# A change to a kernel

A Trainium2 kernel in raw Bass. Each change is traced through the code before it is run; then its result is given, and at the end why.

## The inputs

From the reference program:

~~~python
D_MODEL = 1024
BATCH = 1
SEQ = 256
DEPTH = 2
GRID_W = 64
CTX_LEN = 256
HEAD_DIM = 64
A_Q_HEADS = 6
A_KV_HEADS = 2
B_HEADS = 6
C_GROUPS = 4
C_WIDTH = C_GROUPS * HEAD_DIM
A_Q_W = A_Q_HEADS * HEAD_DIM
A_KV_W = A_KV_HEADS * HEAD_DIM
B_W = B_HEADS * HEAD_DIM
Q_W = A_Q_W + B_W
KV_W = 2 * A_KV_W + 2 * B_W
MIX_W = A_Q_W + B_W + C_WIDTH
PROJ_W = Q_W + KV_W + 3 * C_WIDTH
PROJ_SPLIT = (A_Q_W, Q_W, Q_W + KV_W, Q_W + KV_W + C_WIDTH, Q_W + KV_W + 2 * C_WIDTH)
KV_SPLIT = (A_KV_W, 2 * A_KV_W, 2 * A_KV_W + B_W)
Q_BLOCK = 128
WIN_R = 8
WIN_C = 16
ROPE_FREQS = HEAD_DIM // 4
ROPE_THETA = 10000.0
CONV_W = 3
FFN_DIM = 2816
N_MOD = 9
EPS = 1e-6
SSD_D_INNER = D_MODEL
SSD_HEADDIM = 64
SSD_HEADS = SSD_D_INNER // SSD_HEADDIM
SSD_GROUPS = 2
SSD_STATE = 128
SSD_CONV = 5
SSD_CHUNK = 128
MLSTM_D = D_MODEL
MLSTM_HEADS = 8
MLSTM_HEADDIM = MLSTM_D // MLSTM_HEADS
MLSTM_CHUNK = 128
GLA_HEADS = 4
GLA_DK = D_MODEL // 2
GLA_DV = D_MODEL
GLA_RANK = 16
GLA_TAU = 16.0
def setup_inputs(seed=0):
    out = dict(first_inputs(seed))
    for name, value in second_inputs(seed + 1).items():
        if name != "x":
            out[name + "_2"] = value
    return out
def setup_inputs(seed=0):
    import zlib
    import numpy as np
    out = dict(_drawn_inputs(seed))
    spreads = {}
    factors = {'qk_g': 7.938, 'rpb': 8.0, 'ab_ig_bias_2': 8.0}
    for name, (base, spread) in spreads.items():
        noise = np.random.default_rng([zlib.crc32(name.encode()), seed]).standard_normal(out[name].shape)
        drawn = base * np.exp(spread * noise) if base else spread * noise
        out[name] = jnp.asarray(drawn.astype(out[name].dtype))
    for name, factor in factors.items():
        out[name] = (out[name] * factor).astype(out[name].dtype)
    return out
~~~

## The kernel

This version passes the check below. Parts that the changes do not touch are left out, as marked.

~~~python
import math
from contextlib import ExitStack, contextmanager
import concourse.bass as bass
import numpy as np
from concourse import mybir
F32 = mybir.dt.float32
LN_EXP = "natural_log_exp_and_others"
F32R = mybir.dt.float32r
ACT = mybir.ActivationFunctionType
ALU = mybir.AluOpType
AX_X = mybir.AxisListType.X
ds = bass.ds
P = 128
D = 1024
KD = D // P
S = 256
T2 = 2 * S
ST = S // P
DEPTH = 2
HD = 64
GRID_W, WIN_R, WIN_C = 64, 8, 16
ROWS = S // GRID_W
A_HEADS, A_KV, B_HEADS = 6, 2, 6
# ... lines 24 to 30 left out
SSD_HEADS, SSD_GROUPS, SSD_CONV = 16, 2, 5
# ... lines 32 to 34 left out
RING = 2
ARENA = 20240
SLOT = 4096
ADA_COLS = 384
ADA_FIRST = 6
HALF = SLOT // 2
CONSTS = ["ident", "ones", "half_ones", "upto", "from_", "mask_upto", "mask_from", "rot", "swap",
          "gla_upto", "gla_from"]
def constants():
# ... lines 44 to 58 left out
    half = (np.arange(P) // 16) % 2
# ... lines 60 to 73 left out
    key = np.arange(S) % GRID_W
# ... lines 75 to 81 left out
CONST_W = len(CONSTS) * P + 3 * S
class Signal:
    def __init__(self, sem):
        self.sem = sem
        self.base = 0
    def at(self, n):
        return self.base + n
    def passed(self, n):
        self.base += n
class Chain:
    def __init__(self, sem):
        self.sem = sem
        self.n = 0
    def link(self, eng, ins):
        ins.then_inc(self.sem, 1)
        self.n += 1
        eng.wait_ge(self.sem, self.n)
def turns(eng, n, period, body, first=0, most=None):
# ... lines 100 to 107 left out
        for turn in range(full):
# ... lines 109 to 112 left out
def two_blocks(nc, a, out, stop=None):
    ctx = ExitStack()
    with ctx:
# ... lines 116 to 122 left out
        def signal(name):
            return Signal(ctx.enter_context(nc.semaphore(name)))
        def chain(name):
            return Chain(ctx.enter_context(nc.semaphore(name)))
# ... lines 127 to 137 left out
        const = sb("const", [P, CONST_W])
        ps = ctx.enter_context(nc.psum_tensor("ps", [P, 8, BANK], F32))
# ... lines 140 to 146 left out
        ident, ones = mat("ident"), mat("ones")
        class Arena:
            def __init__(self, start=0):
                self.at = start
            def take(self, *shape):
# ... lines 152 to 154 left out
                assert self.at <= ARENA, self.at
                if len(shape) == 2:
                    v = v.rearrange("p (a b) -> p a b", a=shape[0])
# ... lines 158 to 167 stand in the diff
                   ("ab_conv_b", a["ab_conv_b_2"].rearrange("l (r p) -> (l r) p", p=P)),
                   ("ssd_norm", a["ab_ssd_norm_2"].rearrange("l (r p) -> (l r) p", p=P)),
                   ("mlstm_norm", a["ab_mlstm_norm_2"].rearrange("l (r p) -> (l r) p", p=P)),
# ... lines 171 to 174 left out
        col_at, pieces, n_rows = {}, [], 0
# ... lines 176 to 183 left out
        row_tiles = [min(P, n_rows - P * t) for t in range((n_rows + P - 1) // P)]
        cols = sb("cols", [P, n_rows])
        head_gain = sb("head_gain", [P, DEPTH * 2])
        d_skip = sb("d_skip", [P, KD])
        gate_bias = sb("gate_bias", [P, 64])
        a_log = sb("a_log", [P, 2 * SSD_HEADS])
        mod = sb("mod", [P, DEPTH, N_MOD * KD, 2])
        pre_scale = sb("pre_scale", [P, KD, 2])
        post_scale = sb("post_scale", [P, KD, 2])
        rstd = sb("rstd", [P, T2])
# ... lines 194 to 200 stand in the diff
        high = signal("high_parts_done")
        split = signal("granules_split")
        prod = signal("products_done")
        band_load = signal("bands_loaded")
        flip_load = signal("flip_loaded")
        act_free = signal("act_evacuated")
        dve_free = signal("dve_evacuated")
        gate_done = signal("gate_done")
        loaded = signal("inputs_loaded")
        stored = signal("stored")
        pe_step, act_step, dve_step, pool_step = (signal(f"{e}_step") for e in ("pe", "act", "dve", "pool"))
        aux = signal("second_dve_step")
        sum_ready, h_squared, h_updated, h_updated2, h_scaled, u_high, u_ready, gains = (signal(n) for n in (
            "norm_sum_ready", "h_squared", "h_updated_by_vector", "h_updated_by_gpsimd", "h_scaled",
            "input_high_parts", "input_ready", "gains_ready"))
        conv_done = signal("pair_convolved")
        ahead_high = signal("weights_high_ahead")
# ... lines 218 to 223 stand in the diff
        class Weights:
            def __init__(self, n, loads, parts=1, count=None, split=True, looped=True, first=0):
                self.first = first
                self.n, self.loads, self.parts, self.split = n, loads, parts, split
# ... lines 228 to 233 left out
        def column_tiles(w, k, width):
            v = w.rearrange("(k p) c -> p k c", p=P)
            def loads(i, slot):
                to = ring[slot][:, 0:k * width].rearrange("p (k c) -> p k c", k=k)
                return [(to, v[:, :, ds(i * width, width)])]
            return loads
# ... lines 240 to 259 left out
        plan = {}
        order = []
        def planned(key, weights):
            plan[key] = weights
            order.append(key)
        def row_tiles_of(w, k):
            v = w.rearrange("(k p) c -> p k c", p=P)
            def loads(i, slot):
                n = min(4, k - 4 * i)
                return [(ring[slot][:, 0:n * D].rearrange("p (k c) -> p k c", k=n), v[:, 4 * i:4 * i + n, :])]
# ... lines 270 to 276 stand in the diff
                    planned(("in", l), Weights(len(IN_SPANS), listed_tiles(a["w_in"][l], IN_SPANS), count=granules(IN_SPANS)))
                    planned(("o", l), Weights(2, column_tiles(a["w_o"][l], KD, 512)))
                planned(("up", l, f), Weights(KF // 2, pair_tiles(a["ffn_wi"][l, f], FFN, 256), parts=2))
                planned(("down", l, f), Weights((KF + 3) // 4, row_tiles_of(a["ffn_wo"][l, f], KF), count=[2] * 5 + [1], first=KF // 2 % RING))
# ... lines 281 to 292 left out
        def load(sp, w, i, slot):
            for to, fr in w.loads(i, slot):
                sp.dma_start(to, fr).then_inc(ready[slot].sem, 16)
        def stream(sp, key):
# ... lines 297 to 299 left out
            if w.looped:
                def next_tile(turn, k):
                    sp.wait_ge(gone.sem, gone.at((turn * RING + k + 1) * w.count[0]))
                    load(sp, w, (turn + 1) * RING + k, k)
                turns(sp, max(w.n - RING, 0), RING, next_tile)
            else:
                for i in range(RING, w.n):
                    sp.wait_ge(gone.sem, gone.at(int(done[i - RING + 1])))
                    load(sp, w, i, w.slot(i))
            at = order.index(key) + 1
            if at < len(order):
                following = plan[order[at]]
                last = {i: max(w.same_slot(following.slot(i), w.n)) for i in range(RING)}
                for i in sorted(range(RING), key=last.get):
                    sp.wait_ge(gone.sem, gone.at(int(done[last[i] + 1])))
                    load(sp, following, i, following.slot(i))
        def split_high(act, key, g, slot, tile_turn, raw, shape_of, b):
            tile_loaded(act, key, tile_turn, slot)
            act.wait_ge(prod.sem, prod.at(g - 1))
            act.activation(shape_of(wh[b]), raw, ACT.Copy).then_inc(high.sem, 1)
        def split_low(dve, g, raw, shape_of, b):
            dve.wait_ge(high.sem, high.at(g + 1))
            dve.tensor_tensor(shape_of(wl[b]), raw, shape_of(wh[b]), ALU.subtract).then_inc(split.sem, 1)
        def multiply(pe, to, terms, start=True, stop=True, before=None):
            for n, ((sh, sl), (mh, ml)) in enumerate(terms):
                if before is not None:
                    before(pe, n)
                last = n == len(terms) - 1
# ... lines 328 to 335 left out
        def tile_loaded(pe, key, turn, k):
            w = plan[key]
            if w.looped:
                pe.wait_ge(ready[k].sem, ready[k].at((turn + 1) * 16 * w.parts))
            else:
                i = turn * RING + k
                n = sum(parts_of(w, j) for j in w.same_slot(w.slot(i), i + 1))
                pe.wait_ge(ready[w.slot(i)].sem, ready[w.slot(i)].at(16 * n))
        def stage_done(key, times=1):
            w = plan[key]
            prod.passed(times * sum(w.count))
            if w.split:
                high.passed(times * sum(w.count))
                split.passed(times * sum(w.count))
            for k in range(RING):
                ready[k].passed(times * 16 * sum(parts_of(w, i) for i in w.same_slot(k, w.n)))
        @contextmanager
        def after(key):
            stage_done(key)
            yield
            stage_done(key, -1)
# ... lines 357 to 428 stand in the diff
                last = pe.matmul(ps[q:q + 32, bank, 0:ADA_COLS], act_c[:, kk, :], weights[:, kk, :], start=(kk < 4), stop=(kk >= 4))
            return last
        def ada_columns(pe, bank, rows):
            for m in range(ADA_COLS // P):
                last = pe.matmul(ps[:, bank, 2 * m:2 * m + 2], rows[:, m * P:(m + 1) * P], pick[:, :], start=True, stop=True)
            return last
        def ada_take(dve, bank, chunk):
            n = ADA_COLS // P
# ... lines 437 to 483 stand in the diff
            def __init__(self, tiles):
                self.tiles, self.n = tiles, len(tiles)
                layer, tile = tiles[0]
                self.chunk = layer * N_MOD * KD + tile * (ADA_COLS // P)
            def load(self, act, layer, tile):
                v = a["w_ada"][layer].rearrange("(k p) c -> p k c", p=P)
                act.dma_start(ada_slot, v[:, :, ds(tile * ADA_COLS, ADA_COLS)]).then_inc(ada_loaded.sem, 16)
            def has(self, g):
                return not isinstance(g, int) or g < self.n
            def scalar(self, act, g):
                if not self.has(g):
                    return
                act.wait_ge(ada_multiplied.sem, ada_multiplied.at(g + 1))
                act.activation(ada_row, ps[:, self.ROW_BANK, 0:ADA_COLS], ACT.Copy).then_inc(ada_copied.sem, 1)
# ... lines 498 to 502 left out
            def rows(self, pe, g):
                if self.has(g):
                    pe.wait_ge(ada_loaded.sem, ada_loaded.at(16 * (g + 1)))
                    ada_rows(pe, self.ROW_BANK, ada_slot).then_inc(ada_multiplied.sem, 1)
            def columns(self, pe, g):
                if self.has(g):
                    pe.wait_ge(ada_copied.sem, ada_copied.at(g + 1))
                    pe.wait_ge(ada_taken.sem, ada_taken.at(g))
                    ada_columns(pe, self.COLUMN_BANK, ada_row).then_inc(ada_turned.sem, 1)
            def vector(self, dve, g):
                if self.has(g):
                    dve.wait_ge(ada_turned.sem, ada_turned.at(g + 1))
                    ada_take(dve, self.COLUMN_BANK, self.chunk + g * (ADA_COLS // P)).then_inc(ada_taken.sem, 1)
# ... lines 516 to 519 left out
        class Norm:
            def __init__(self, T, scale, shift=None, scales=None, n_scales=0, post=None):
                self.T, self.scale, self.shift, self.scales, self.n_scales = T, scale, shift, scales, n_scales
                self.post = post
                self.n_s = T // S
                mem = Arena()
                self.sq, self.scaled = mem.take(KD, T), mem.take(KD, T)
                self.parts = [(k, s, slice(s * S, (s + 1) * S)) for k in range(KD) for s in range(self.n_s)]
# ... lines 528 to 549 stand in the diff
                        ins = act.activation(uh[:, k, t], self.scaled[:, k, t], ACT.Copy)
                    else:
                        ins = act.activation(uh[:, k, t], self.scaled[:, k, t], ACT.Identity, bias=self.shift(k, s))
                    ins.then_inc(u_high.sem, 1)
# ... lines 554 to 561 stand in the diff
                last.then_inc(sum_ready.sem, 1)
            def vector(self, dve, low_of):
                if self.post is not None:
                    self.post.vector(dve, lambda: low_of(0))
                    low_of(1)
# ... lines 567 to 577 stand in the diff
                                                 in1=rstd[:, t], op0=ALU.mult, op1=ALU.mult).then_inc(h_scaled.sem, 1)
                    if n >= lag:
                        k, s, t = self.parts[n - lag]
                        dve.wait_ge(u_high.sem, u_high.at(n - lag + 1))
# ... lines 582 to 589 left out
            def gpsimd(self, pool):
                if self.post is not None:
                    self.post.gpsimd(pool)
# ... lines 593 to 600 stand in the diff
                if self.post is not None:
                    self.post.done()
        def norm1(l, i, gi, T=T2, post=None):
# ... lines 604 to 612 left out
        def norm2(i, which, post=None):
            return Norm(S, lambda k, s: col("norm_g_2", (i * 4 + which) * KD + k), post=post)
        class Residual:
            def __init__(self, T, scale, scales=None, n_scales=0):
                self.T, self.scale, self.scales, self.n_scales = T, scale, scales, n_scales
                self.n_s = T // S
                mem = Arena()
                self.sq, self.part, self.y0 = mem.take(KD, T), mem.take(KD, T), mem.take(T)
                self.order = [*range(1, KD), 0]
            def scalar(self, act, between=lambda: None):
                T = self.T
                act.preload_act_table_set(LN_EXP)
                for k in self.order:
                    if k == 0:
                        act.wait_ge(dve_step.sem, dve_step.at(1))
                    act.activation(self.sq[:, k, :], ps[:, k, 0:T] if k else self.y0, ACT.Square).then_inc(act_step.sem, 1)
# ... lines 629 to 631 left out
                act.activation(rstd[:, 0:T], rstd[:, 0:T], ACT.Exp, scale=-0.5).then_inc(act_step.sem, 1)
            def tensor(self, pe):
                pe.wait_ge(dve_step.sem, dve_step.at(1))
                for n, k in enumerate(self.order):
                    pe.wait_ge(act_step.sem, act_step.at(n + 1))
                    last = pe.matmul(ps[:, 0, 0:self.T], ones, self.sq[:, k, :], start=(n == 0), stop=(n == KD - 1))
                last.then_inc(pe_step.sem, 1)
            def vector(self, dve, between=lambda: None):
# ... lines 640 to 646 left out
                for k in range(KD):
                    for s in range(n_s):
                        t = slice(s * S, (s + 1) * S)
                        dve.scalar_tensor_tensor(out=self.part[:, k, t], in0=ps[:, k, t] if k else self.y0[:, t], scalar=self.scale(k, s),
                                                 in1=rstd[:, t], op0=ALU.mult, op1=ALU.mult).then_inc(dve_step.sem, 1)
# ... lines 652 to 665 left out
        def residual1(l, i, gi, weight, T=T2):
# ... lines 667 to 679 left out
                def _(act):
                    r.scalar(act)
                @block.tensor
                def _(pe):
                    r.tensor(pe)
                @block.vector
                def _(dve):
                    r.vector(dve)
                @block.gpsimd
                def _(pool):
                    r.gpsimd(pool)
# ... lines 691 to 697 left out
        class Down:
# ... lines 699 to 706 left out
            def weights_high(self, act, g):
                tile_loaded(act, self.key, g // 2 // RING, (g // 2) % RING)
                act.wait_ge(prod.sem, prod.at(g - 1))
# ... lines 710 to 718 left out
            def input_high(self, act, g):
                with after(self.up_key):
                    if g < 2:
                        act.wait_ge(prod.sem, prod.at(0))
                    act.wait_ge(dve_free.sem, dve_free.at(2 * g + 2))
                    of, to_h, _ = self.inputs(g)
                    act.activation(to_h, of, ACT.Copy).then_inc(high.sem, 1)
# ... lines 726 to 744 left out
            def tensor(self, pe):
# ... lines 746 to 748 left out
                with after(self.up_key):
                    for g in range(self.n):
                        pe.wait_ge(split.sem, split.at(g + 1))
                        _, xh, xl = self.inputs(g)
                        for kk in range(2):
                            for j in (6, 7, 0, 1, 4, 5, 2, 3):
# ... lines 755 to 758 left out
                                last = multiply(pe, ps[:, j, 0:self.T], [((wh[g % 2][:, c], wl[g % 2][:, c]), (xh[:, kk, :], xl[:, kk, :]))],
# ... lines 760 to 770 left out
        def split_pairs(key, act=None, dve=None):
            def high_of(turn, k):
                raw, shaped = pair_granule(k)
                split_high(act, key, turn * 4 + k, k // 2, turn, raw, shaped, k % 2)
            def low_of(turn, k):
                raw, shaped = pair_granule(k)
                split_low(dve, turn * 4 + k, raw, shaped, k % 2)
            return high_of if act is not None else low_of
        def pair_products(pe, key, norm, free, ada=None):
            pairs = 4 if ada is None else 2
            def granule(turn, k):
# ... lines 782 to 788 left out
                for part in range(2):
                    last = multiply(pe, ps[:, 2 * (k % pairs) + part, 0:T],
# ... lines 791 to 796 left out
        def ahead(turn, k, lead=2):
            return (turn, k + lead) if k + lead < 4 else (turn + 1, k + lead - 4)
        def ffn1(l, f, norm, bands_of=None, ada=None):
# ... lines 800 to 803 left out
            with stage() as block:
                @block.sync
                def _(sp):
                    stream(sp, key)
                    down.sync(sp)
                @block.tensor
                def _(pe):
                    norm.tensor(pe)
                    pair_products(pe, key, norm, dve_free, ada)
                    down.tensor(pe)
                @block.scalar
                def _(act):
                    high_of = split_pairs(key, act=act)
# ... lines 817 to 835 left out
                def _(dve):
                    low_of = split_pairs(key, dve=dve)
# ... lines 838 to 854 left out
                def _(pool):
                    norm.gpsimd(pool)
                    if bands_of is not None:
                        load_bands(pool, bands_of)
# ... lines 859 to 869 left out
        class Wide:
# ... lines 871 to 882 left out
            def tensor(self, pe):
                for g in range(self.n):
# ... lines 885 to 887 left out
                    for m in range(self.G):
                        c = slice(m * P, (m + 1) * P)
                        last = multiply(pe, ps[:, g * self.G + m, 0:self.T],
# ... lines 891 to 896 left out
                def _(sp):
                    stream(sp, w.key)
                @block.scalar
                def _(act):
                    for g in range(w.n):
                        w.high(act, g)
                @block.vector
                def _(dve):
                    for g in range(w.n):
                        w.low(dve, g)
                @block.tensor
                def _(pe):
                    w.tensor(pe)
            stage_done(w.key)
        def listed(key, spans, items, norm, beside=None):
# ... lines 912 to 930 left out
                def _(sp):
                    stream(sp, key)
# ... lines 933 to 968 left out
                def _(dve):
                    def split_one(g):
                        split_low(dve, g, *granule(g), g % 2)
                    norm.vector(dve, split_one)
                    steps(split_one, lambda g: take(dve, 1, dve_free, g), beside.vector(dve) if beside else lambda g: None)
                @block.gpsimd
                def _(pool):
                    norm.gpsimd(pool)
# ... lines 977 to 980 left out
        def chunk_item(tile, m, t0, t1, to, scale=1.0):
# ... lines 982 to 985 left out
        def token_item(tile, c0, n, tiles, to, scale=1.0):
# ... lines 987 to 1013 left out
        bias = Arena(ARENA - B_HEADS * ST * S).take(B_HEADS, ST, S)
# ... lines 1015 to 1018 left out
            pool.dma_start(flip, a["const"][:, CONST_W:CONST_W + P]).then_inc(flip_load.sem, 16)
# ... lines 1020 to 1038 left out
                def _(pe):
                    for hh in range(B_HEADS):
                        pe.matmul(ps[:, hh, :], flip, bands[:, hh, :], start=True, stop=True).then_inc(pe_step.sem, 1)
                @block.vector
                def _(dve):
                    for hh in range(B_HEADS):
                        dve.wait_ge(pe_step.sem, pe_step.at(hh + 1))
                        dve.tensor_tensor(bias[:, hh], ps[:, hh, :].rearrange("p (t k) -> p t k", t=ST),
                                          window.unsqueeze(1).broadcast_to([P, ST, S]), ALU.add)
# ... lines 1048 to 1257 left out
                def _(pe):
                    for t in range(ST):
                        for half in range(2):
                            g = 2 * t + half
                            for m in range(4):
                                tr = pe.transpose(ps[:, g, m * P:(m + 1) * P], h[:, 4 * half + m, t * P:(t + 1) * P], ident)
                            tr.then_inc(pe_step.sem, 1)
                @block.vector
                def _(dve):
                    for g in range(2 * ST):
                        dve.wait_ge(pe_step.sem, pe_step.at(g + 1))
                        dve.tensor_copy(tokens[:, g // 2, (g % 2) * 512:(g % 2 + 1) * 512], ps[:, g, :]).then_inc(dve_step.sem, 1)
                @block.sync
                def _(sp):
                    for t in range(ST):
                        sp.wait_ge(dve_step.sem, dve_step.at(2 * t + 2))
                        sp.dma_start(out[0, t * P:(t + 1) * P, :], tokens[:, t, :]).then_inc(stored.sem, 16)
                    sp.wait_ge(stored.sem, stored.at(16 * ST))
# ... lines 1276 to 1284 left out
                def _(sp):
                    stream(sp, key)
                    down.sync(sp)
                @block.tensor
                def _(pe):
                    norm.tensor(pe)
                    pair_products(pe, key, norm, dve_free)
                    down.tensor(pe)
# ... lines 1293 to 1358 left out
                def _(pool):
                    norm.gpsimd(pool)
# ... lines 1361 to 1384 left out
                def _(sp):
                    stream(sp, key)
# ... lines 1387 to 1555 left out
                def _(act):
                    act.preload_act_table_set(LN_EXP)
                    link = lambda ins: act_chain.link(act, ins)
                    act.activation(a_log[:, :], a_log[:, :], ACT.Exp).then_inc(act_step.sem, 1)
                    act.wait_ge(dve_step.sem, dve_step.at(1))
                    link(act.activation(soft, gate_x, ACT.Abs))
                    link(act.activation(soft, soft, ACT.Exp, scale=-1.0))
                    act.activation(soft, soft, ACT.Ln, bias=ones[:, 0:1]).then_inc(act_step.sem, 1)
# ... lines 1564 to 1946 left out
        def gla_prepare():
            with stage() as block:
                @block.sync
                def _(sp):
                    sp.dma_start(w2[0:GLA_RANK], a["c_gate_w2_2"][0].rearrange("i r c -> r i c")).then_inc(loaded.sem, 16)
                @block.gpsimd
                def _(pool):
                    pool_chain.link(pool, pool.memset(restart, 1.0))
                    pool.memset(restart[:, 0, 0::GLA_CHUNK], 0.0).then_inc(pool_step.sem, 1)
                    pool.memset(restart[:, 1, GLA_CHUNK - 1::GLA_CHUNK], 0.0).then_inc(pool_step.sem, 1)
                    pool.wait_ge(pool_step.sem, pool_step.at(2))
# ... lines 1958 to 1980 left out
                def _(act):
# ... lines 1982 to 1984 left out
                    act.activation(low_t[0:GLA_RANK].rearrange("p a b -> p (a b)"), ps[0:GLA_RANK, 0, :], ACT.Copy).then_inc(act_step.sem, 1)
                    for d in range(2):
# ... lines 1987 to 1989 left out
                        act.activation(eb[:, d], eb[:, d], ACT.Ln, bias=ones[:, 0:1]).then_inc(act_step.sem, 1)
                    for d in range(2):
# ... lines 1992 to 1995 left out
                        act.activation(qin[:, d], la[:, d], ACT.Exp, scale=1.0 / GLA_TAU).then_inc(act_step.sem, 1)
# ... lines 1997 to 2034 left out
        def gla():
# ... lines 2036 to 2041 left out
            with stage() as block:
# ... lines 2043 to 2085 left out
                def _(act):
                    for hh in range(GLA_HEADS):
                        act.wait_ge(output.sem, output.at(hh + 1))
                        act.activation(u32[:, 2 * hh:2 * hh + 2, :], ps[:, 5, :].rearrange("p (a b) -> p a b", a=2), ACT.Copy).then_inc(act_step.sem, 1)
# ... lines 2090 to 2108 left out
                                    dve.wait_ge(dve_step.sem, dve_step.at(8 * hh + 2 + 2 * (n - 1) + d + 1))
                                    dve.scalar_tensor_tensor(out=gst[:, d, n, :], in0=gst[:, d, n - 1, :], scalar=dec[:, d, hh, c:c + 1],
                                                             in1=new, op0=ALU.mult, op1=ALU.add).then_inc(dve_step.sem, 1)
            pe_step.passed(2 * GLA_HEADS)
# ... lines 2113 to 2119 stand in the diff
            T = S if l == DEPTH - 1 else T2
            before = residual1(l - 1, 6, 5, 0.5) if l else None
            program += [lambda l=l, r=before: ffn1(l, 0, norm1(l, 0, 0, post=r), l, adas.get((l, 0))),
# ... lines 2123 to 2125 left out
                        lambda l=l, T=T: ffn1(l, 1, norm1(l, 6, 4, T, residual1(l, 3, 3, 1.0, T)),
                                               ada=adas.get((l, 1)))]
# ... lines 2128 to 2136 left out
        for step in program[:stop]:
# ... lines 2138 to 2161 left out
~~~

## The check

Each version is built for the chip and then run in the instruction-level simulator with its race detector on. The run must end, and the outputs must be finite and agree with the reference within bounds. A version can fail by a data race, a semaphore race, a deadlock, NaN or inf, wrong values, a read of memory that it has not written, or a refusal by the build. The simulator fills memory that was never written with NaN and refuses most reads of bytes that still belong to an earlier tile.

## Change 1, to the kernel above

~~~diff
--- before.py
+++ after.py
@@ -158,10 +158,10 @@
                 if len(shape) == 3:
                     v = v.rearrange("p (a b c) -> p a b c", a=shape[0], b=shape[1])
                 return v
-        vectors = [("b_ada", a["b_ada"].rearrange("l (r p) -> (l r) p", p=P)),
-                   ("c", a["c"].rearrange("l (r p) -> (l r) p", p=P)),
+        vectors = [("c", a["c"].rearrange("l (r p) -> (l r) p", p=P)),
                    ("c_ctx", a["c_ctx"].rearrange("(r p) -> r p", p=P)),
                    ("norm_g", a["norm_g"].rearrange("l i (r p) -> (l i r) p", p=P)),
+                   ("b_ada", a["b_ada"].rearrange("l (r p) -> (l r) p", p=P)),
                    ("conv_w", a["conv_w"].rearrange("l i (r p) -> (l i r) p", p=P)),
                    ("norm_g_2", a["norm_g_2"].rearrange("l i (r p) -> (l i r) p", p=P)),
                    ("ab_conv_w", a["ab_conv_w_2"].rearrange("l i (r p) -> (l i r) p", p=P)),
@@ -194,7 +194,6 @@
         eps = sb("eps", [P, 1])
         act_c = sb("act_c", [P, KD, 32])
         pick = sb("pick", [P, 2])
-        mod_rows = Arena(12288).take(2, ADA_COLS)
         def col(name, i, n=1):
             return cols[:, col_at[name] + i:col_at[name] + i + n]
         ready = [signal(f"slot{i}_loaded") for i in range(RING)]
@@ -218,6 +217,9 @@
         gelu_done = signal("gelu_done")
         ada_loaded, ada_multiplied, ada_copied, ada_turned, ada_taken = (signal(n) for n in (
             "ada_tile_loaded", "ada_tile_multiplied", "ada_rows_copied", "ada_columns_made", "ada_columns_taken"))
+        first_loaded, pick_loaded, tokens_loaded, const_loaded, gain_loaded, x_squared, x_summed = (signal(n) for n in (
+            "first_vectors_loaded", "pick_loaded", "tokens_loaded", "const_loaded", "gains_loaded", "x_squared", "x_summed"))
+        ada_ready = [signal(f"ada_tile{i}_loaded") for i in range(ADA_FIRST)]
         act_chain, dve_chain, pool_chain = chain("act_chain"), chain("dve_chain"), chain("pool_chain")
         def stage():
             return nc.Block(no_gpsimd_drain=True)
@@ -270,7 +272,6 @@
             return loads
         def granules(spans):
             return [(sum(n for _, n in span) + 255) // 256 for span in spans]
-        planned("ada", Weights(ADA_FIRST, column_tiles(a["w_ada"][0], KD, ADA_COLS), split=False))
         for l in range(DEPTH):
             for f in range(2):
                 if f == 1:
@@ -357,72 +358,146 @@
         def slot_view(k, n_k, width):
             return ring[k][:, 0:n_k * width].rearrange("p (k c) -> p k c", k=n_k)
         def setup():
+            first_key = order[0]
             mem = Arena()
+            tiles = [slot_view(i, KD, ADA_COLS) for i in range(RING)] + [mem.take(KD, ADA_COLS) for _ in range(ADA_FIRST - RING)]
+            mod_rows = mem.take(2, ADA_COLS)
             rows = mem.take(len(row_tiles), P)
             tokens = mem.take(2 * ST, D)
-            groups = len(row_tiles) + KD
-            n_loads = 1 + 1 + len(pieces) + 2 * ST + 4 + 4
+            sq = mem.take(4, T2)
+            w_ada = a["w_ada"][0].rearrange("(k p) c -> p k c", p=P)
+            EARLY = 2
+            early, late = ([p_ for p_ in pieces if (p_[1] < EARLY) == now] for now in (True, False))
+            groups = EARLY + KD + len(row_tiles) - EARLY
+            bank_of = lambda g: 4 + g % 3
+            SQUARES = {2: (0, 1), 3: (2, 3, 4), 4: (5, 6, 7)}
+            TOKENS = {0: (0, 1, 2), 1: (3, 4, 5), 2: (6, 7)}
             with stage() as block:
                 @block.sync
                 def _(sp):
-                    sp.dma_start(const[:, :], a["const"][:, 0:CONST_W]).then_inc(loaded.sem, 16)
-                    sp.dma_start(pick[:, :], a["const"][:, CONST_W + P:CONST_W + P + 2]).then_inc(loaded.sem, 16)
-                    for v, t, r, m in pieces:
-                        sp.dma_start(rows[r:r + m, t, :], v).then_inc(loaded.sem, 16)
-                    for t in range(ST):
-                        sp.dma_start(tokens[:, t, :], a["x"][0, t * P:(t + 1) * P, :]).then_inc(loaded.sem, 16)
-                        sp.dma_start(tokens[:, ST + t, :], a["ctx"][0, t * P:(t + 1) * P, :]).then_inc(loaded.sem, 16)
-                    for half in range(2):
-                        sp.dma_start(head_gain[half * HD:(half + 1) * HD, :],
-                                     a["qk_g"].rearrange("l i d -> d (l i)"),
-                                     allow_slow_non_contiguous=True).then_inc(loaded.sem, 16)
-                        sp.dma_start(d_skip[half * HD:(half + 1) * HD, :],
-                                     bass.AP(a["ab_d_skip_2"].tensor, half, [[0, HD], [2, KD]]),
-                                     allow_slow_non_contiguous=True).then_inc(loaded.sem, 16)
-                    for v, at, n in ((a["ab_dt_bias_2"], 0, 32), (a["ab_ig_bias_2"], 32, 16), (a["ab_fg_bias_2"], 48, 16)):
-                        sp.dma_start(gate_bias[:, at:at + n], bass.AP(v.tensor, 0, [[0, P], [1, n]])).then_inc(loaded.sem, 16)
-                    sp.dma_start(a_log[:, :], bass.AP(a["ab_a_log_2"].tensor, 0, [[0, P], [1, 32]])).then_inc(loaded.sem, 16)
+                    sp.dma_start(const[:, 0:P], a["const"][:, 0:P]).then_inc(first_loaded.sem, 16)
+                    for v, t, r, m in early:
+                        sp.dma_start(rows[r:r + m, t, :], v).then_inc(first_loaded.sem, 16)
+                    for i in range(ADA_FIRST):
+                        sp.dma_start(tiles[i], w_ada[:, :, i * ADA_COLS:(i + 1) * ADA_COLS]).then_inc(ada_ready[i].sem, 16)
                     for i in range(RING):
-                        load(sp, plan[order[0]], i, i)
-                @block.tensor
-                def _(pe):
-                    pe.wait_ge(loaded.sem, loaded.at(16 * n_loads))
-                    for t, m in enumerate(row_tiles):
-                        pe.transpose(ps[:, t % 8, 0:m], rows[0:m, t, :], ident[0:m, 0:m]).then_inc(prod.sem, 1)
-                    for j in range(KD):
-                        g = len(row_tiles) + j
-                        if g >= 8:
-                            pe.wait_ge(dve_free.sem, dve_free.at(g - 7))
-                        for t in range(2 * ST):
-                            last = pe.transpose(ps[:, g % 8, t * P:(t + 1) * P], tokens[:, t, j * P:(j + 1) * P], ident)
-                        last.then_inc(prod.sem, 1)
+                        sp.wait_ge(ada_multiplied.sem, ada_multiplied.at(i + 1))
+                        load(sp, plan[first_key], i, i)
                 @block.gpsimd
                 def _(pool):
                     pool.memset(act_c[:, :, :], 0.0).then_inc(pool_step.sem, 1)
+                    pool.dma_start(pick[:, :], a["const"][:, CONST_W + P:CONST_W + P + 2]).then_inc(pick_loaded.sem, 16)
+                    for v, t, r, m in late:
+                        pool.dma_start(rows[r:r + m, t, :], v).then_inc(loaded.sem, 16)
+                @block.tensor
+                def _(pe):
+                    def turned(g):
+                        if g >= 3:
+                            pe.wait_ge(dve_free.sem, dve_free.at(g - 2))
+                    def columns(i):
+                        pe.wait_ge(ada_copied.sem, ada_copied.at(i + 1))
+                        if i >= 2:
+                            pe.wait_ge(ada_taken.sem, ada_taken.at(i))
+                        ada_columns(pe, 2 + i % 2, mod_rows[:, i % 2, :]).then_inc(ada_turned.sem, 1)
+                    pe.wait_ge(first_loaded.sem, first_loaded.at(16 * (1 + len(early))))
+                    for t in range(EARLY):
+                        pe.transpose(ps[:, bank_of(t), 0:P], rows[:, t, :], ident).then_inc(prod.sem, 1)
+                    pe.wait_ge(act_free.sem, act_free.at(2))
+                    pe.wait_ge(pick_loaded.sem, pick_loaded.at(16))
+                    for i in range(ADA_FIRST):
+                        pe.wait_ge(ada_ready[i].sem, ada_ready[i].at(16))
+                        if i >= 2:
+                            pe.wait_ge(ada_copied.sem, ada_copied.at(i - 1))
+                        ada_rows(pe, i % 2, tiles[i]).then_inc(ada_multiplied.sem, 1)
+                        if i >= 1:
+                            columns(i - 1)
+                        for j in TOKENS.get(i, ()):
+                            g = EARLY + j
+                            if j == 0:
+                                pe.wait_ge(tokens_loaded.sem, tokens_loaded.at(16 * 2 * ST))
+                            turned(g)
+                            for t in range(2 * ST):
+                                last = pe.transpose(ps[:, bank_of(g), t * P:(t + 1) * P], tokens[:, t, j * P:(j + 1) * P], ident)
+                            last.then_inc(prod.sem, 1)
+                        for k in SQUARES.get(i, ()):
+                            if k == 0:
+                                pe.wait_ge(const_loaded.sem, const_loaded.at(16))
+                            pe.wait_ge(x_squared.sem, x_squared.at(k + 1))
+                            pe.matmul(ps[:, 7, :], ones, sq[:, k % 4, :], start=(k == 0), stop=(k == KD - 1)).then_inc(x_summed.sem, 1)
+                    columns(ADA_FIRST - 1)
+                    pe.wait_ge(loaded.sem, loaded.at(16 * len(late)))
+                    for t in range(EARLY, len(row_tiles)):
+                        g, m = KD + t, row_tiles[t]
+                        turned(g)
+                        pe.transpose(ps[:, bank_of(g), 0:m], rows[0:m, t, :], ident[0:m, 0:m]).then_inc(prod.sem, 1)
                 @block.vector
                 def _(dve):
                     dve.memset(eps[:, :], EPS).then_inc(ada_taken.sem, 1)
-                    for t, m in enumerate(row_tiles):
-                        dve.wait_ge(prod.sem, prod.at(t + 1))
-                        dve.tensor_copy(cols[:, t * P:t * P + m], ps[:, t % 8, 0:m]).then_inc(dve_free.sem, 1)
-                    for j in range(KD):
-                        g = len(row_tiles) + j
+                    def take_cols(g, t):
+                        m = row_tiles[t]
                         dve.wait_ge(prod.sem, prod.at(g + 1))
-                        dve.tensor_copy(h[:, j, :], ps[:, g % 8, :]).then_inc(dve_free.sem, 1)
+                        dve.tensor_copy(cols[:, t * P:t * P + m], ps[:, bank_of(g), 0:m]).then_inc(dve_free.sem, 1)
+                    def take_mod(i):
+                        dve.wait_ge(ada_turned.sem, ada_turned.at(i + 1))
+                        ada_take(dve, 2 + i % 2, i * (ADA_COLS // P)).then_inc(ada_taken.sem, 1)
+                    for t in range(EARLY):
+                        take_cols(t, t)
+                    for i in range(ADA_FIRST):
+                        if i >= 1:
+                            take_mod(i - 1)
+                        for j in TOKENS.get(i, ()):
+                            g = EARLY + j
+                            dve.wait_ge(prod.sem, prod.at(g + 1))
+                            dve.tensor_copy(h[:, j, :], ps[:, bank_of(g), :]).then_inc(dve_free.sem, 1)
+                    take_mod(ADA_FIRST - 1)
+                    dve.wait_ge(gain_loaded.sem, gain_loaded.at(16 * 8))
+                    dve.tensor_scalar(head_gain[:, 0::2], head_gain[:, 0::2], HD ** -0.5, None, ALU.mult)
+                    for t in range(EARLY, len(row_tiles)):
+                        take_cols(KD + t, t)
                 @block.scalar
                 def _(act):
-                    act.wait_ge(dve_free.sem, dve_free.at(len(row_tiles)))
+                    for t in range(ST):
+                        act.dma_start(tokens[:, t, :], a["x"][0, t * P:(t + 1) * P, :]).then_inc(tokens_loaded.sem, 16)
+                        act.dma_start(tokens[:, ST + t, :], a["ctx"][0, t * P:(t + 1) * P, :]).then_inc(tokens_loaded.sem, 16)
+                    act.wait_ge(dve_free.sem, dve_free.at(1))
                     act.wait_ge(pool_step.sem, pool_step.at(1))
                     act.activation(act_c[:, :, 0], col("c", 0, KD), ACT.Silu).then_inc(act_free.sem, 1)
                     act.activation(act_c[:, :, 1], col("c_ctx", 0, KD), ACT.Silu).then_inc(act_free.sem, 1)
                     for _ in range(6):
                         act.nop().then_inc(act_free.sem, 1)
+                    act.dma_start(const[:, P:CONST_W], a["const"][:, P:CONST_W]).then_inc(const_loaded.sem, 16)
+                    for half in range(2):
+                        act.dma_start(head_gain[half * HD:(half + 1) * HD, :],
+                                      a["qk_g"].rearrange("l i d -> d (l i)"),
+                                      allow_slow_non_contiguous=True).then_inc(gain_loaded.sem, 16)
+                        act.dma_start(d_skip[half * HD:(half + 1) * HD, :],
+                                      bass.AP(a["ab_d_skip_2"].tensor, half, [[0, HD], [2, KD]]),
+                                      allow_slow_non_contiguous=True).then_inc(gain_loaded.sem, 16)
+                    for v, at, n in ((a["ab_dt_bias_2"], 0, 32), (a["ab_ig_bias_2"], 32, 16), (a["ab_fg_bias_2"], 48, 16)):
+                        act.dma_start(gate_bias[:, at:at + n], bass.AP(v.tensor, 0, [[0, P], [1, n]])).then_inc(gain_loaded.sem, 16)
+                    act.dma_start(a_log[:, :], bass.AP(a["ab_a_log_2"].tensor, 0, [[0, P], [1, 32]])).then_inc(gain_loaded.sem, 16)
+                    act.preload_act_table_set(LN_EXP)
+                    for i in range(ADA_FIRST):
+                        if i == ADA_FIRST - 1:
+                            act.wait_ge(x_summed.sem, x_summed.at(KD))
+                            act_chain.link(act, act.activation(rstd[:, :], ps[:, 7, :], ACT.Ln, scale=1.0 / D, bias=eps[:, 0:1]))
+                            act.activation(rstd[:, :], rstd[:, :], ACT.Exp, scale=-0.5)
+                        act.wait_ge(ada_multiplied.sem, ada_multiplied.at(i + 1))
+                        if i >= 2:
+                            act.wait_ge(ada_turned.sem, ada_turned.at(i - 1))
+                        act.activation(mod_rows[:, i % 2, :], ps[:, i % 2, 0:ADA_COLS], ACT.Copy).then_inc(ada_copied.sem, 1)
+                        for k in SQUARES.get(i + 1, ()):
+                            act.wait_ge(dve_free.sem, dve_free.at(EARLY + k + 1))
+                            if k >= 4:
+                                act.wait_ge(x_summed.sem, x_summed.at(k - 3))
+                            act.activation(sq[:, k % 4, :], h[:, k, :], ACT.Square).then_inc(x_squared.sem, 1)
             prod.passed(groups)
             dve_free.passed(groups)
             act_free.passed(8)
             pool_step.passed(1)
-            ada_taken.passed(1)
-            loaded.passed(16 * n_loads)
+            for s_ in (ada_multiplied, ada_copied, ada_turned):
+                s_.passed(ADA_FIRST)
+            ada_taken.passed(1 + ADA_FIRST)
         def ada_rows(pe, bank, weights):
             for kk in range(KD):
                 q = 32 * (kk % 4)
@@ -437,47 +512,6 @@
             return dve.tensor_tensor(mod[:, :, :, :].rearrange("p l c s -> p (l c) s")[:, ds(chunk, n), :],
                                      ps[:, bank, 0:2 * n].rearrange("p (a b) -> p a b", a=n),
                                      cols[:, ds(col_at["b_ada"] + chunk, n)].unsqueeze(2).broadcast_to([P, n, 2]), ALU.add)
-        def modulation():
-            key = "ada"
-            w = plan[key]
-            with stage() as block:
-                @block.sync
-                def _(sp):
-                    stream(sp, key)
-                @block.tensor
-                def _(pe):
-                    def rows(turn, k):
-                        tile_loaded(pe, key, turn, k)
-                        pe.wait_ge(act_free.sem, act_free.at(turn * 2 + k - 1))
-                        ada_rows(pe, k, slot_view(k, KD, ADA_COLS)).then_inc(prod.sem, 1)
-                    def columns(turn, k):
-                        pe.wait_ge(act_free.sem, act_free.at(turn * 2 + k + 1))
-                        pe.wait_ge(dve_free.sem, dve_free.at(turn * 2 + k - 1))
-                        ada_columns(pe, 2 + k, mod_rows[:, k, :]).then_inc(pe_step.sem, 1)
-                    def step(turn, k):
-                        rows(turn if k == 0 else turn + 1, 1 - k)
-                        columns(turn, k)
-                    rows(0, 0)
-                    turns(pe, w.n - 1, 2, step)
-                    columns((w.n - 1) // 2, (w.n - 1) % 2)
-                @block.scalar
-                def _(act):
-                    def tile(turn, k):
-                        act.wait_ge(prod.sem, prod.at(turn * 2 + k + 1))
-                        act.wait_ge(dve_free.sem, dve_free.at(turn * 2 + k - 1))
-                        act.activation(mod_rows[:, k, :], ps[:, k, 0:ADA_COLS], ACT.Copy).then_inc(act_free.sem, 1)
-                    turns(act, w.n, 2, tile)
-                @block.vector
-                def _(dve):
-                    def tile(turn, k):
-                        i = turn * 2 + k
-                        dve.wait_ge(pe_step.sem, pe_step.at(i + 1))
-                        ada_take(dve, 2 + k, i * (ADA_COLS // P)).then_inc(dve_free.sem, 1)
-                    turns(dve, w.n, 2, tile)
-            stage_done(key)
-            act_free.passed(w.n)
-            pe_step.passed(w.n)
-            dve_free.passed(w.n)
         class Ada:
             LOOPED = 16
             ROW_BANK, COLUMN_BANK = 4, 5
@@ -528,22 +562,19 @@
             def scalar(self, act, high_of):
                 T = self.T
                 if self.post is None:
-                    act.preload_act_table_set(LN_EXP)
-                if self.post is not None:
+                    high_of(0)
+                else:
                     self.post.scalar(act, lambda: high_of(0))
                     high_of(1)
-                for k in range(KD):
-                    if self.post is not None:
+                    for k in range(KD):
                         if k % 2:
                             act.wait_ge(h_updated.sem, h_updated.at(k // 2 + 1))
                         else:
                             act.wait_ge(h_updated2.sem, h_updated2.at(k // 2 + 1))
-                    act.activation(self.sq[:, k, :], h[:, k, 0:T], ACT.Square).then_inc(h_squared.sem, 1)
-                if self.post is None:
-                    high_of(0)
-                act.wait_ge(sum_ready.sem, sum_ready.at(1))
-                act_chain.link(act, act.activation(rstd[:, 0:T], ps[:, 0, 0:T], ACT.Ln, scale=1.0 / D, bias=eps[:, 0:1]))
-                act.activation(rstd[:, 0:T], rstd[:, 0:T], ACT.Exp, scale=-0.5).then_inc(h_squared.sem, 1)
+                        act.activation(self.sq[:, k, :], h[:, k, 0:T], ACT.Square).then_inc(h_squared.sem, 1)
+                    act.wait_ge(sum_ready.sem, sum_ready.at(1))
+                    act_chain.link(act, act.activation(rstd[:, 0:T], ps[:, 0, 0:T], ACT.Ln, scale=1.0 / D, bias=eps[:, 0:1]))
+                    act.activation(rstd[:, 0:T], rstd[:, 0:T], ACT.Exp, scale=-0.5).then_inc(h_squared.sem, 1)
                 for n, (k, s, t) in enumerate(self.parts):
                     act.wait_ge(h_scaled.sem, h_scaled.at(n + 1))
                     if self.shift is None:
@@ -554,8 +585,9 @@
                 if self.post is None:
                     high_of(1)
             def tensor(self, pe):
-                if self.post is not None:
-                    self.post.tensor(pe)
+                if self.post is None:
+                    return
+                self.post.tensor(pe)
                 for k in range(KD):
                     pe.wait_ge(h_squared.sem, h_squared.at(k + 1))
                     last = pe.matmul(ps[:, 0, 0:self.T], ones, self.sq[:, k, :], start=(k == 0), stop=(k == KD - 1))
@@ -567,11 +599,12 @@
                 if self.scales is not None:
                     self.scales(dve)
                     dve.wait_ge(gains.sem, gains.at(self.n_scales))
-                if self.post is None:
-                    low_of(0)
-                dve.wait_ge(h_squared.sem, h_squared.at(KD + 1))
+                if self.post is not None:
+                    dve.wait_ge(h_squared.sem, h_squared.at(KD + 1))
                 lag = 2
                 for n in range(len(self.parts) + lag):
+                    if n == 4 and self.post is None:
+                        low_of(0)
                     if n < len(self.parts):
                         k, s, t = self.parts[n]
                         dve.scalar_tensor_tensor(out=self.scaled[:, k, t], in0=h[:, k, t], scalar=self.scale(k, s),
@@ -593,8 +626,9 @@
             def input_ready(self, pe, k):
                 pe.wait_ge(u_ready.sem, u_ready.at(self.n_s * (k + 1)))
             def done(self):
-                h_squared.passed(KD + 1)
-                sum_ready.passed(1)
+                if self.post is not None:
+                    h_squared.passed(KD + 1)
+                    sum_ready.passed(1)
                 gains.passed(self.n_scales)
                 for s_ in (h_scaled, u_high, u_ready):
                     s_.passed(len(self.parts))
@@ -2113,7 +2147,7 @@
             output.passed(GLA_HEADS)
             act_step.passed(GLA_HEADS)
             dve_step.passed(8 * GLA_HEADS)
-        program = [setup, modulation]
+        program = [setup]
         tiles = [(l, t) for l in range(DEPTH) for t in range(N_MOD * D // ADA_COLS)][ADA_FIRST:]
         adas = {(0, 0): Ada(tiles[:KF]), (0, 1): Ada(tiles[KF:])}
         for l in range(DEPTH):
~~~

### Trace

1. The hunks in order.
- `vectors`: `b_ada` moves behind `c`, `c_ctx` and `norm_g`.
- The global `mod_rows` goes.
- Seven signals and `ada_ready[0..5]` are added.
- The plan entry "ada" goes.
- `setup` is rewritten. It takes over the six ada tiles (rows in banks 0 and 1, columns in 2 and 3), uses banks 4 to 6 for transposes and bank 7 for the sum of squares, and takes arena space for `tiles`, `mod_rows`, `rows`, `tokens` and `sq`. Its base bookkeeping changes.
- `modulation` goes.
- `Norm` without `post` skips squares, sum and rstd, and moves `low_of(0)` to n == 4.
- `done` is conditional; `program` loses `modulation`.

2. Do the first two row tiles hold what is read early? `c` and `c_ctx` are 8 rows each and `b_ada` is 2*9*8 = 144. With six gains per layer `norm_g` would be 96, which makes exactly 256; its shape is not printed. Silu reads rows 0 to 15, in tile 0, and waits `dve_free.at(1)`. `take_mod(0)` reads `b_ada` columns after both `take_cols` on the same queue, before which PE needed `first_loaded` at 16*(1+len(early)). `early` selects `p_[1] < 2`, so every piece of those tiles is counted. Closed on that count.

3. Arena space, in elements: tiles 4*8*384 = 12288, mod_rows 768, tokens 4096, sq 4*512 = 2048, in all 19200. The limit 20240 leaves 1040, enough for eight row tiles of 128. The printed vectors beyond 256 rows suggest about four tiles, hence 19712, or 78848 of 80960 bytes. It fits if the unprinted vectors are small.

4. Transpose banks. `bank_of(g)` is 4+g%3, and `turned(g)` waits `dve_free` at g-2. At g=3 the wait is 1, so group 0 in bank 4 is evacuated. At g=9 it is 7, so group 6. Late tiles start at g=10 and wait 8, so group 7. DVE evacuates in the order 0, 1, 2 to 9, then 10 onward, matching PE's order. Closed.

5. Ada row and column banks. PE row i waits `ada_copied` at i-1, so copy i-2 has drained bank i%2. ACT copy i waits `ada_turned` at i-1, so columns i-2 has finished reading `mod_rows[i%2]`. Columns i waits `ada_taken.at(i)`; the eps memset counts one, so i means takes 0 to i-2. At i=2 the wait is 2, memset plus take 0; at i=5 it is 5, takes 0 to 3. All hold.

6. Could the three queues deadlock? PE i=2 needs squares 0 and 1, which ACT makes in its trip 1 after `dve_free` 3 and 4, from tokens of trip 0. ACT trip 2 makes 2, 3, 4; k=4 waits `x_summed` 1, from PE trip 2. ACT trip 3 makes 5, 6, 7; k=7 waits 4, and PE trip 3 reaches 5. ACT trip 5 waits 8, reached in PE trip 4 without needing copy 5. DVE's `take_mod(1)` in its trip 2 needs columns 1, which PE issues before its trip-2 tokens. No cycle.

7. Square buffer and rstd. `sq[k%4]` is rewritten after matmul k-4. Ln reads bank 7 after all eight matmuls, and Exp follows through `act_chain.link`. `eps` is ordered before Ln: columns 2 needed `ada_taken` 2, and ACT's trip 4 waited `ada_turned` 3. The first norm reads `rstd` after the stage ends.

8. New loads. Ident has `first_loaded`, `pick` has `pick_loaded`, and `ones` has `const_loaded` before the first square matmul. The eight gain DMAs (4+3+1) match 16*8. Ring slots are reloaded after `ada_multiplied` i+1, when tile i has been consumed. `stage_done("ada")` disappears together with the ada increments of `ready`, so base 0 for `order[0]` is right.

9. Does PE read `act_c` after both Silus? PE waits `act_free.at(2)`, and behind the Silus stand six `act.nop().then_inc(act_free.sem, 1)`. The Trainium skill's PSUM page says a nop is run by the sequencer, which waits only for dispatch of earlier instructions, so a nop's increment may fire early. Formerly no wait on `act_free` followed inside the stage; now one does. Two nop increments could meet the wait while a Silu runs. Whether the detector treats nops so is not printed; this stays open as a possible fault.

10. Norm without `post`: `high_of(0)` runs first on ACT, and DVE's `low_of(0)` at n=4 waits for that increment. At n=4 DVE has waited for `u_high` up to 2, which needs only ACT after `high_of(0)`. No cycle. `done` skips exactly the unissued increments of `h_squared` and `sum_ready`.

11. Base bookkeeping for every reused semaphore. `prod` and `dve_free` get `groups` = 2+8+row_tiles-2, matching transposes and evacuations. `act_free` 8, `pool_step` 1, the ada three 6 and `ada_taken` 7 match. `loaded` remains: the late pieces do `pool.dma_start(rows[...]).then_inc(loaded.sem, 16)`, and the old `loaded.passed(16 * n_loads)` is deleted with no substitute. After setup the hardware count is 16*len(late), at least 16, while `loaded.base` is 0.

12. Is `loaded` used again? Yes: `gla_prepare` does `sp.dma_start(w2[0:GLA_RANK], ...).then_inc(loaded.sem, 16)`. Its waiting line falls in left-out lines; a wait through `loaded.at(16)` would ask for 16 absolute. Conv and second-program vectors lie in late tiles, so at least that many increments have already arrived. Such a wait passes at once, with the `w2` DMA in flight, and the consumer of `w2` would read bytes still being written. No clear of the semaphore is printed, and a stage boundary does not lower the count. `Signal.at` is just base plus n, so nothing printed closes the gap.

13. Weighing. Banks, counts and queue order in setup close. Two weak places remain: the nop increments ahead of the `act_c` read, and the unadvanced base of `loaded`, which on every schedule would leave the `w2` DMA unordered with its reader. The old counts on `loaded` are complete before the later wait, so a data race is likelier to be reported than a semaphore race. The forecast is a data race, with the unseen wait line as the main uncertainty.

Verdict before the run: it fails with a data race (chance of passing: 17 in 100).

### Result

The version failed with a semaphore race.

~~~text
SemaphoreRace: PE (I-123) waits for semaphore $107 act_evacuated >= 2, which can be met by Activation (I-332) (incremented it to 1), Activation (I-333) (incremented it to 2) and also by Activation (I-334) (incremented it to 3), Activation (I-335) (incremented it to 4), Activation (I-336) (incremented it to 5): on hardware the wait may pass after either.
~~~

## Why change 1 failed

Another version passed the same check. Against the failing version (the hunks that bear on the fault; one other is left out):

~~~diff
--- before.py
+++ after.py
@@ -217,8 +217,8 @@
         gelu_done = signal("gelu_done")
         ada_loaded, ada_multiplied, ada_copied, ada_turned, ada_taken = (signal(n) for n in (
             "ada_tile_loaded", "ada_tile_multiplied", "ada_rows_copied", "ada_columns_made", "ada_columns_taken"))
-        first_loaded, pick_loaded, tokens_loaded, const_loaded, gain_loaded, x_squared, x_summed = (signal(n) for n in (
-            "first_vectors_loaded", "pick_loaded", "tokens_loaded", "const_loaded", "gains_loaded", "x_squared", "x_summed"))
+        first_loaded, late_loaded, pick_loaded, tokens_loaded, const_loaded, gain_loaded, x_squared, x_summed = (signal(n) for n in (
+            "first_vectors_loaded", "late_vectors_loaded", "pick_loaded", "tokens_loaded", "const_loaded", "gains_loaded", "x_squared", "x_summed"))
         ada_ready = [signal(f"ada_tile{i}_loaded") for i in range(ADA_FIRST)]
         act_chain, dve_chain, pool_chain = chain("act_chain"), chain("dve_chain"), chain("pool_chain")
         def stage():
@@ -388,7 +388,7 @@
                     pool.memset(act_c[:, :, :], 0.0).then_inc(pool_step.sem, 1)
                     pool.dma_start(pick[:, :], a["const"][:, CONST_W + P:CONST_W + P + 2]).then_inc(pick_loaded.sem, 16)
                     for v, t, r, m in late:
-                        pool.dma_start(rows[r:r + m, t, :], v).then_inc(loaded.sem, 16)
+                        pool.dma_start(rows[r:r + m, t, :], v).then_inc(late_loaded.sem, 16)
                 @block.tensor
                 def _(pe):
                     def turned(g):
@@ -402,7 +402,7 @@
                     pe.wait_ge(first_loaded.sem, first_loaded.at(16 * (1 + len(early))))
                     for t in range(EARLY):
                         pe.transpose(ps[:, bank_of(t), 0:P], rows[:, t, :], ident).then_inc(prod.sem, 1)
-                    pe.wait_ge(act_free.sem, act_free.at(2))
+                    pe.wait_ge(act_free.sem, act_free.at(8))
                     pe.wait_ge(pick_loaded.sem, pick_loaded.at(16))
                     for i in range(ADA_FIRST):
                         pe.wait_ge(ada_ready[i].sem, ada_ready[i].at(16))
@@ -425,7 +425,7 @@
                             pe.wait_ge(x_squared.sem, x_squared.at(k + 1))
                             pe.matmul(ps[:, 7, :], ones, sq[:, k % 4, :], start=(k == 0), stop=(k == KD - 1)).then_inc(x_summed.sem, 1)
                     columns(ADA_FIRST - 1)
-                    pe.wait_ge(loaded.sem, loaded.at(16 * len(late)))
+                    pe.wait_ge(late_loaded.sem, late_loaded.at(16 * len(late)))
                     for t in range(EARLY, len(row_tiles)):
                         g, m = KD + t, row_tiles[t]
                         turned(g)
~~~

The setup stage makes eight `act_free` increments: two on the Silu activations, then six from `act.nop().then_inc(act_free.sem, 1)`. PE waits in the same stage with `pe.wait_ge(act_free.sem, act_free.at(2))`. The message names five Activation increments; I-332 and I-333 are likely the Silus, and I-334 to I-336 likely three of the nops. Two of the nops' increments can bring the count to 2, so the wait does not identify the Silus.

The deciding rule comes from the message, and the Trainium skill's PSUM page supports it: a nop runs on the sequencer, which waits only for earlier instructions to be dispatched, so its increment is no completion signal.

The repair is `act_free.at(8)`. Two plus six is eight and the stage makes no other `act_free` increment, so the wait now needs both Silus. That cures the order and does not merely silence the check.

A chip could be harmed: PE could pass on two nop increments while a Silu still writes `act_c`, which `ada_rows` reads next. Not run on a chip.

The nops stood in the passing kernel too. There no wait on `act_free` stood inside `setup`; the first came in `modulation`, a later block.

The trace in hindsight. Step 9 reached the cause: "Two nop increments could meet the wait while a Silu runs." It then left it open as depending on the detector, though the PSUM page cited there settles the nop.

Step 13 forecast a data race, which is false for the nops: the check reported the wait itself as a semaphore race. Step 13 also rested its forecast on `loaded`. But `program = [setup]` runs first, and the `act_free` wait stands in `setup`, while the `w2` load stands in `gla_prepare`.

Step 12's stale base is consistent with the printed code, but its effect is not run. The passing version lacks it: `late_loaded` takes the late loads, so `loaded` keeps base 0 and count 0 through setup. Step 13's preference for a data race also lacked support, since nothing printed says which race the check reports when old increments meet a later wait.

No step visited the added `dve.tensor_scalar(head_gain[:, 0::2], ...)`. The old setup has no such factor and no removed line compensates, but parts of the kernel and one hunk of the passing version are not printed, so whether wrong values would have followed is not settled.

To carry over. When a change adds a wait inside a stage whose semaphore is also raised by nops, count every increment that can meet it: a threshold below the stage's total can be reached by the nops instead of the producers, unless the nops' increments are ordered after the wait or after the producers' increments.
